# A change to a kernel

A Trainium2 kernel in raw Bass. Each change is traced through the code before it is run; then its result is given, and at the end why.

## The inputs

From the reference program:

~~~python
D_MODEL = 1024
BATCH = 1
SEQ = 512
DEPTH = 2
DEC_BATCH = 1
DEC_SEQ = 64
PAST_LEN = 256
CHUNK = 64
N_A = DEPTH // 2
N_B = DEPTH - N_A
A_HEADS = 16
Q_LORA = 384
KV_LORA = 256
NOPE_DIM = 64
ROPE_DIM = 32
V_DIM = 64
QK_DIM = NOPE_DIM + ROPE_DIM
ROPE_THETA = 10000.0
Q_BLOCK = 128
B_HEADS = 16
B_HEAD_DIM = D_MODEL // B_HEADS
LEFT_CHUNKS = 8
B_WINDOW = LEFT_CHUNKS * CHUNK
REL_CLIP = 128
P_HEADS = 8
N_KEYS = 128
N_EXPERTS = N_KEYS * N_KEYS
P_DKEY = 128
P_HALF = P_DKEY // 2
P_TOPK = 16
PEER_BLOCK = 128
NEG = -1e30
kernel_name = "yoco_mla_band_peer_stream_step"
_drawn_inputs = setup_inputs
def setup_inputs(seed: int = 0) -> dict:
    key = jax.random.key(seed)
    ks = iter(jax.random.split(key, 48))
    def nrm(shape, scale):
        return jax.random.normal(next(ks), shape, jnp.float32) * scale
    def gain(shape):
        return 1.0 + nrm(shape, 0.05)
    D = D_MODEL
    b_cache = min(B_WINDOW, PAST_LEN)
    return {
        "x_prompt": nrm((BATCH, SEQ, D), 1.0),
        "x_sample": nrm((DEC_BATCH, DEC_SEQ, D), 1.0),
        "c_prompt": nrm((BATCH, D), 1.0),
        "c_sample": nrm((DEC_BATCH, D), 1.0),
        "cache_a_ckv": nrm((N_A, DEC_BATCH, PAST_LEN, KV_LORA), 1.0),
        "cache_a_krope": nrm((N_A, DEC_BATCH, PAST_LEN, ROPE_DIM), 1.0),
        "cache_b_k": nrm((DEC_BATCH, b_cache, B_HEADS, B_HEAD_DIM), 1.0),
        "cache_b_v": nrm((DEC_BATCH, b_cache, B_HEADS, B_HEAD_DIM), 1.0),
        "ada_w": nrm((DEPTH, D, 6 * D), 0.5 * D ** -0.5),
        "ada_b": nrm((DEPTH, 6 * D), 0.02),
        "norm_mix_w": gain((DEPTH, D)),
        "norm_ffn_w": gain((DEPTH, D)),
        "a_w_in": nrm((N_A, D, Q_LORA + KV_LORA + ROPE_DIM), D ** -0.5),
        "a_q_lora_norm": gain((N_A, Q_LORA)),
        "a_kv_lora_norm": gain((N_A, KV_LORA)),
        "a_w_uq": nrm((N_A, Q_LORA, A_HEADS * QK_DIM), Q_LORA ** -0.5),
        "a_w_ukv": nrm((N_A, KV_LORA, A_HEADS * (NOPE_DIM + V_DIM)), KV_LORA ** -0.5),
        "a_q_norm": gain((N_A, QK_DIM)),
        "a_k_norm": gain((N_A, QK_DIM)),
        "a_w_o": nrm((N_A, A_HEADS * V_DIM, D), (A_HEADS * V_DIM) ** -0.5),
        "kv_ada_w": nrm((D, 2 * D), 0.5 * D ** -0.5),
        "kv_ada_b": nrm((2 * D,), 0.02),
        "kv_norm_w": gain((D,)),
        "b_w_kv": nrm((D, 2 * B_HEADS * B_HEAD_DIM), D ** -0.5),
        "b_k_norm": gain((B_HEAD_DIM,)),
        "b_w_q": nrm((N_B, D, B_HEADS * B_HEAD_DIM), D ** -0.5),
        "b_q_norm": gain((N_B, B_HEAD_DIM)),
        "b_rel_bias": nrm((N_B, B_HEADS, 2 * REL_CLIP + 1), 0.5),
        "b_w_o": nrm((N_B, B_HEADS * B_HEAD_DIM, D), (B_HEADS * B_HEAD_DIM) ** -0.5),
        "p_w_q": nrm((DEPTH, D, P_HEADS * P_DKEY), D ** -0.5),
        "p_subkeys": nrm((DEPTH, P_HEADS, 2, N_KEYS, P_HALF), P_HALF ** -0.5),
        "p_u": nrm((DEPTH, N_EXPERTS, D), D ** -0.5),
        "p_v": nrm((DEPTH, N_EXPERTS, D), P_HEADS ** -0.5),
    }
def setup_inputs(seed=0):
    import zlib
    import numpy as np
    out = dict(_drawn_inputs(seed))
    spreads = {}
    factors = {'cache_a_krope': 3.75,
     'norm_ffn_w': 2.802,
     'a_q_lora_norm': 8.0,
     'a_q_norm': 8.0,
     'a_k_norm': 8.0,
     'b_q_norm': 8.0,
     'b_rel_bias': 2.943}
    for name, (base, spread) in spreads.items():
        noise = np.random.default_rng([zlib.crc32(name.encode()), seed]).standard_normal(out[name].shape)
        drawn = base * np.exp(spread * noise) if base else spread * noise
        out[name] = __import__('jax').numpy.asarray(drawn.astype(out[name].dtype))
    for name, factor in factors.items():
        out[name] = (out[name] * factor).astype(out[name].dtype)
    return out
~~~

## The kernel

This version passes the check below. Parts that the changes do not touch are left out, as marked.

~~~python
from contextlib import ExitStack
import numpy as np
import concourse.bass as bass
from concourse import mybir
F32 = mybir.dt.float32
U32 = mybir.dt.uint32
ALU = mybir.AluOpType
ACT = mybir.ActivationFunctionType
AX = mybir.AxisListType
D = 1024
C = D // 128
SEQ = 512
DEC = 64
PAST = 256
CHUNK = 64
HEADS = 16
Q_LORA = 384
KV_LORA = 256
NOPE = 64
ROPE = 32
HALF = ROPE // 2
QK = NOPE + ROPE
VD = 64
LAT = Q_LORA + KV_LORA + ROPE
BD = 64
REL = 128
PH = 8
NKEYS = 128
TOPK = 16
NEG = -1e30
LOWEST = -3.0e38
AT_SQUARES, AT_NORM, AT_TURN, AT_GAIN = 6, 8, 10, 12
EPS = 1e-6
TILES = 5
PT = SEQ // 128
ROWS = [128] * PT + [DEC]
MODS = 14
ADA_BLOCK = 512
ADA_BLOCKS = MODS * D // ADA_BLOCK
ADA_GROUPS = ADA_BLOCKS // 4
EARLY = 3
LATE = EARLY + 2
RAMP = ["ll" + "AAAlAAlAAA" + "BBBBlBBlBB" + "lClClClClCl", "aal" * 8 + "aaaaa", "ssssLssLL",
        "ccpccpl" * 4 + "e" + "ccpccpl" * 3 + "cpcpl" + "cp" * 5 + "e" + "cp" * 3,
        "bddp" * 9 + "bbdd" * 6 + "t" + "rdrdr" + "d" * 13 + "rrr", "kdh" * 17 + "f" + "kdhkdhhh"]
U_SLOTS = 4
V_SLOTS = 8
STRIDE = 32
WINDOW = 64
EXPERTS = PH * TOPK
COLS = [EXPERTS] * PT + [EXPERTS // 2]
FIRST = 4
STRIP = 512
WIDE, NARROW = 4, 4
CANDIDATES = WIDE * TOPK + (TOPK - WIDE) * NARROW
ORDER = [PT] + list(range(PT))
# ... lines 57 to 62 stand in the diff
    return 0 if t < PT else 1
def build(nc, a, o):
    ctx = ExitStack()
    with ctx:
        def sb(name, n, parts=128, dt=F32):
            return ctx.enter_context(nc.sbuf_tensor(name, [parts, n], dt))
        sem_names = {}
        def sem(name):
            if name not in sem_names:
                sem_names[name] = ctx.enter_context(nc.semaphore(name))
            return sem_names[name]
        X = sb("X", TILES * D)
        G = sb("G", 2 * D)
        A = sb("A", 43936)
        ident = sb("ident", 128)
        eps = sb("eps", 1)
        rope = sb("rope", PT * ROPE)
        rows_r = sb("rows_r", Q_LORA + KV_LORA)
        qkw = sb("qkw", 2 * QK)
        modT = sb("modT", 2 * MODS * C)
        normw = sb("normw", 5 * C)
        gain = sb("gain", 2 * 5 * C)
        iota = sb("iota", TOPK)
        masks = sb("masks", 128 + CHUNK)
        stat = sb("stat", 112)
        cs = sb("cs", 32 * C)
        head_gain = sb("head_gain", 2)
        cT = sb("cT", 3 * 2 * C)
        P = ctx.enter_context(nc.psum_tensor("P", [128, 8, 512], F32))
        xt = [X[:, t * D:(t + 1) * D] for t in range(TILES)]
        G_mix, G_ffn = G[:, 0:D], G[:, D:2 * D]
        def chunks(at):
            return A[:, at:at + D].rearrange("p (c n) -> p c n", c=C)
        def matrix(at, n, c):
            return A[:, at:at + c * n].rearrange("p (c n) -> p c n", c=c)
        u_slot = [A[:, D * b:D * (b + 1)] for b in range(U_SLOTS)]
        v_slot = [A[:, D * b:D * (b + 1)] for b in range(U_SLOTS, U_SLOTS + V_SLOTS)]
        spread = A[:, 12288:14368]
        spread_at = A[:, 12288:14336].rearrange("p (i x) -> p i x", x=STRIDE)
        w_pq = matrix(14368, D, C)
        ringA = [A[:, 22560 + 1792 * b:24352 + 1792 * b] for b in range(2)]
        ringB = [A[:, 22560 + 1152 * b:23712 + 1152 * b] for b in range(2)]
        strips = [A[:, at:at + STRIP] for at in (24864, 24864 + STRIP, 38688, 38688 + STRIP)]
        probs = [A[:, 26144 + 512 * b:26656 + 512 * b] for b in range(2)]
        probT = [A[:, 27168 + 512 * b:27680 + 512 * b].rearrange("p (b n) -> p b n", n=128) for b in range(2)]
        turner = [A[:, 28192 + 128 * b:28320 + 128 * b] for b in range(2)]
        w_o = [A[:, 28448 + D * b:28448 + D * (b + 1)] for b in range(2)]
        oT = chunks(30496)
        qTp = oT
        xn = A[:, 31520:32544]
        hT = chunks(32544)
# ... lines 114 to 168 left out
        for stage in range(UNITS - 1):
            norms.append((f"ffn{(stage + 1) // TILES}", ORDER[(stage + 1) % TILES]))
            if MIDDLE <= stage < MIDDLE + TILES:
                norms.append(("mid", ORDER[stage - MIDDLE]))
        norm_at = {x: i for i, x in enumerate(norms)}
        NORM_BANK = {"ffn0": 0, "mid": 0, "ffn1": 0}
        KEYS_A = [("past", 0), ("past", 1), ("new", PT)] + [("new", t) for t in range(PT)]
# ... lines 176 to 183 left out
        for n in range(EARLY, len(KEYS_A)):
# ... lines 185 to 195 left out
            if ahead < TILES:
                uses += parts("latT", ahead, 2)
            uses += parts("keysT", n, 4)
        uses += parts("qT", TILES - 1, 4)
        banks, before = {}, {}
        for i, x in enumerate(uses):
            banks[x] = i % 6 if i < sample_uses else 6 + i % 2
            before[x] = [y for y in uses[:i] if banks[y] == banks[x]][-1:]
        def bank_of(*use):
            return banks[use]
        def emptied(kind, i, x):
            if kind == "xn":
                return ("half_modulated", i + 1) if x == 0 else ("hT_ready", norm_at["mix0", ORDER[i]] + 1)
            name, parts = {"keys": ("k_copied", 2), "values": ("v_copied", 2), "lat": ("lat_copied", 2), "latT": ("latents_copied", 2),
                           "q": ("q_copied", 4), "qT": ("qT_copied", 4), "keysT": ("keysT_copied", 4)}[kind]
            return name, parts * i + x + 1
        def scratch(name, *shape):
            return nc.dram_tensor(name, shape, F32).ap()
        mod_dram = scratch("mod_scratch", 2, MODS, D)
        qA_dram = scratch("qA_scratch", TILES, HEADS, QK, 128)
        kA_dram = [scratch("kAp_scratch", HEADS, QK, SEQ), scratch("kAs_scratch", HEADS, QK, PAST + DEC)]
        vA_dram = [scratch("vAp_scratch", C, 128, PT, 128), scratch("vAs_scratch", C, 128, 3, 128)]
        qB_dram = scratch("qB_scratch", TILES, C, 128, 128)
        kB_dram = [scratch("kBp_scratch", C, 128, SEQ), scratch("kBs_scratch", C, 128, DEC)]
        vB_dram = [scratch("vBp_scratch", C, 128, PT, 128), scratch("vBs_scratch", C, DEC, 128)]
        def unit(layer, k):
            return layer * TILES + k
        def place(u):
            return u // TILES, u % TILES
        def mods_of(lo, hi):
            if lo < 1:
                return first_mods
            if lo < EARLY:
                return early_mods[:, ADA_BLOCK * (lo - 1):ADA_BLOCK * (hi - 1)]
            if lo < LATE:
                return late_mods[:, ADA_BLOCK * (lo - EARLY):ADA_BLOCK * (hi - EARLY)]
            return early_mods[:, ADA_BLOCK * (lo - LATE):ADA_BLOCK * (hi - LATE)]
        def mods_bank(g):
            return 6 + g % 2 if g < LATE else g - 3
        def piece_slot(p):
            slots = [q % 3 if q < 9 else 1 + (q + 1) % 2 if q < 4 * LATE else 3 + q % 2 for q in range(p + 1)]
            return ada_w[slots[p]], f"ada_w{slots[p]}_loaded", 16 * slots.count(slots[p])
        def ada_b(lo, hi, q):
            return a["ada_b"].rearrange("(g q n) -> q g n", q=4, n=ADA_BLOCK)[q][lo:hi]
        def mod_rows(lo, hi, q):
            return mod_dram.rearrange("s j n -> s (j n)").rearrange("s (g q n) -> s q g n", q=4, n=ADA_BLOCK)[:, q, lo:hi, :]
        def piece_rows(p):
            g, c = p // 4, 2 * ADA_BLOCK * (p % 4)
            return a["ada_w"][4 * g:4 * g + 4].rearrange("b p n -> p b n")[:, :, c:c + 2 * ADA_BLOCK]
        def has_middle(stage):
# ... lines 246 to 255 stand in the diff
            return 1 if u >= ALONE else ROWS[ORDER[u % TILES]] // STRIDE
        def added_at(u, rows=0):
            return sum(ROWS[ORDER[i % TILES]] // together(i) for i in range(u)) + (rows // together(u) if rows else 0)
        def v_at(u):
            return sum(ROWS[ORDER[i % TILES]] for i in range(u))
        def row_slot(u, i):
            at = v_at(u) + i
            if u < UNITS - 1:
                return v_slot[at % V_SLOTS], f"v{at % V_SLOTS}_gathered", 16 * (at // V_SLOTS + 1)
            b, turn = i % (V_SLOTS + U_SLOTS), i // (V_SLOTS + U_SLOTS)
            if b < V_SLOTS:
                return v_slot[b], f"v{b}_gathered", 16 * (v_at(u) // V_SLOTS + turn + 1)
            return u_slot[b - V_SLOTS], f"u{b - V_SLOTS}_gathered", 16 * (u_at(UNITS) // U_SLOTS + turn + 1)
        def keys_loaded(pair):
            return 16 * sum(3 if p // C == 5 and ORDER[0] == PT else 2 for p in range(pair % 2, pair + 1, 2))
        def values_loaded(pair):
            return 16 * sum(1 if ORDER[p // C % TILES] < PT else 2 for p in range(pair % 2, pair + 1, 2))
        def keys_of(t):
            return 128 * (t + 1) if t < PT else PAST + DEC
        def blocks_of(t):
            n = keys_of(t)
            return [min(128, n - s) for s in range(0, n, 128)]
        class Chain:
            def __init__(self, eng, name):
                self.eng, self.sem, self.n = eng, sem(name), 0
            def __call__(self, ins):
                self.n += 1
                ins.then_inc(self.sem, 1)
                self.eng.wait_ge(self.sem, self.n)
        def pull(side, n=1):
            for _ in range(n):
                next(side, None)
        block = ctx.enter_context(nc.Block())
        @block.sync
        def _(sp):
            def load(dst, src, name, **kw):
                sp.dma_start(dst, src, **kw).then_inc(sem(name), 16)
            def rows_of(t):
                return slice(t * 128, (t + 1) * 128)
            def biases_of_mods(lo, hi, name):
                for q in range(4):
                    load(mods_of(lo, hi)[32 * q:32 * q + 2, :].rearrange("s (g n) -> s g n", n=ADA_BLOCK),
                         ada_b(lo, hi, q).partition_broadcast(2), name)
            def pass_mods(lo, hi, name):
                sp.wait_ge(sem("mods_summed"), hi)
                for q in range(4):
                    load(mod_rows(lo, hi, q), mods_of(lo, hi)[32 * q:32 * q + 2, :].rearrange("s (g n) -> s g n", n=ADA_BLOCK), f"{name}_stored")
                sp.wait_ge(sem(f"{name}_stored"), 16 * 4)
                for s in range(2):
                    load(modTv[:, s, 2 * lo:2 * hi, :], mod_dram[s, 2 * lo:2 * hi, :].rearrange("j (p c) -> p j c", c=C), f"{name}_loaded")
# ... lines 306 to 327 left out
            def attention(layer, k):
# ... lines 329 to 349 left out
                def values(g):
# ... lines 351 to 360 left out
                    elif t < PT:
# ... lines 362 to 391 left out
            def rows_of_selection():
                sp.wait_ge(sem("values_summed"), HEADS)
                for c in range(C):
                    if c == 3:
                        sp.wait_ge(sem("out_chunks"), C)
                    elif c >= 4:
# ... lines 398 to 440 left out
            for u in range(1, UNITS):
                layer, k = place(u)
# ... lines 443 to 463 left out
                elif u == 2:
                    projections_stored(len(KEYS_A))
                    sp.wait_ge(sem("lat_stored"), 32 * TILES)
                    sp.wait_ge(sem("q_turned"), 4 * TILES)
                    sp.wait_ge(sem("keys_turned"), 4 * len(KEYS_A))
# ... lines 469 to 480 left out
        def _(pe):
# ... lines 482 to 508 left out
            def block_rows(n):
                kind, k = KEYS_A[n]
# ... lines 511 to 529 left out
            def multiply_values(n, half):
# ... lines 531 to 533 left out
                ins.then_inc(sem("v_multiplied"), 1)
# ... lines 535 to 562 left out
            def multiply_queries(i, x):
# ... lines 564 to 569 left out
                ins.then_inc(sem("q_multiplied"), 1)
            def turn_heads(kind, x, rows, r, b, name):
                for h in range(4):
                    ins = pe.transpose(P[0:QK, b, h * 128:h * 128 + r], rows.rearrange("p (h e) -> p h e", h=HEADS)[0:r, 4 * x + h, :], ident[0:r, 0:r])
# ... lines 574 to 582 left out
            def project(n):
# ... lines 584 to 613 left out
                if n == len(KEYS_A) - 1:
# ... lines 615 to 711 left out
            def select(layer, k):
                t, u = ORDER[k], unit(layer, k)
                if u:
                    pe.wait_ge(sem("expertsT_ready"), u)
# ... lines 716 to 756 left out
            def turn_experts(layer, k):
                t, u = ORDER[k], unit(layer, k)
                pe.wait_ge(sem("experts_chosen"), 2 * u + 2)
                pe.wait_ge(sem("mixed"), min(u + 2, UNITS))
# ... lines 761 to 777 left out
            def add_values(layer, k, m):
# ... lines 779 to 782 left out
                for first in range(0, js, n):
                    for j in range(first, first + n):
                        _, name, count = row_slot(u, m * js + j)
                        pe.wait_ge(sem(name), count)
                    for b in range(2):
                        for j in range(first, first + n):
                            row, _, _ = row_slot(u, m * js + j)
                            w = STRIDE * ((m * js + j) % WINDOW) + STRIDE - 1 - m
                            ins = pe.matmul(Y[32 * j:32 * j + 32, b, :], spread[:, w:w + STRIDE], row[:, 512 * b:512 * b + 512],
# ... lines 792 to 819 left out
            def project_rest():
                for n in range(EARLY, len(KEYS_A)):
# ... lines 822 to 828 left out
            for part in RAMP:
                for x in part:
                    pull(steps.get(x, iter(())))
            pe.wait_ge(sem("qT_copied"), 4 * TILES)
            pe.wait_ge(sem("keysT_copied"), 4 * len(KEYS_A))
            for stage in range(UNITS + 1):
                ready = select(*place(stage + 1)) if stage + 1 < UNITS else iter(())
                between = middle(stage - MIDDLE) if has_middle(stage) else iter(())
                heads = attention(*place(stage + 2)) if stage + 2 < UNITS else iter(())
                if stage == 0:
                    continue
                if stage:
                    u = stage - 1
                    turn_weights(*place(u))
                    if u:
                        pe.wait_ge(sem("experts_added"), u)
                    for m in range(STRIDE):
                        add_values(*place(u), m)
                        if stage == 1 and m == 8:
                            turn_experts(0, 1)
                        if 8 <= m < 14 if stage == 1 else 1 <= m < 7:
                            pull(ready)
                        if m in (7, 14, 16):
                            pull(between)
                        elif 8 <= m < 14:
                            pull(between, 4)
                        pull(heads, pulls(stage, m))
                for left in (ready, between, heads):
                    for _ in left:
                        pass
                if stage + 1 < UNITS:
                    turn_experts(*place(stage + 1))
        @block.scalar
        def _(act):
# ... lines 863 to 882 left out
            def block(n):
                kind, k = KEYS_A[n]
                return (0, k) if kind == "new" and k < PT else (1, k if kind == "past" else 2)
            def block_rows(n):
                kind, k = KEYS_A[n]
# ... lines 888 to 904 left out
            def copy_values(n):
# ... lines 906 to 908 left out
                for half in range(2):
                    act.wait_ge(sem("v_multiplied"), 2 * n + half + 1)
# ... lines 911 to 962 left out
            def copy_latents(i):
                r = ROWS[ORDER[i]]
                if i >= 2:
                    act.wait_ge(sem("v_multiplied"), 2 * (i + 1))
                    act.wait_ge(sem("q_multiplied"), 4 * (i - 1))
# ... lines 968 to 971 left out
            def copy_raw_queries(i, x):
                r = ROWS[ORDER[i]]
                act.wait_ge(sem("q_multiplied"), 4 * i + x + 1)
# ... lines 975 to 1000 left out
            def project(n):
# ... lines 1002 to 1037 left out
                if n == len(KEYS_A) - 1:
# ... lines 1039 to 1100 left out
            def select(layer, k):
# ... lines 1102 to 1107 left out
                if u == 1:
                    act.wait_ge(sem("kA0_stored"), 16 * len(KEYS_A))
# ... lines 1110 to 1148 left out
            def place_row(u):
                act.wait_ge(sem("dots_done"), u_at(u))
                act.wait_ge(sem("mixed"), UNITS)
# ... lines 1152 to 1160 left out
                act.wait_ge(sem("bk_squares_summed"), i + 1)
                act.activation(stat[0:r, 48:64], stat[0:r, 32:48], ACT.Sqrt, scale=1.0 / BD, bias=eps[0:r, :]).then_inc(sem("bk_rms"), 1)
                act.wait_ge(sem("mid_chunks"), 3 * C * i + 2 * C)
                for b in range(2):
                    ins = act.copy(vst[0:r, 512 * b:512 * b + 512], P[0:r, 4 + b, :])
                ins.then_inc(sem("bv_copied"), 1)
            def middle_query_squares(i):
                r = ROWS[ORDER[i]]
                act.wait_ge(sem("mid_chunks"), 3 * C * i + 3 * C)
                for b in range(2):
                    ins = act.activation(xn[0:r, 512 * b:512 * b + 512], P[0:r, 2 + b, :], ACT.Square)
                ins.then_inc(sem("bq_squared"), 1)
                act.wait_ge(sem("bq_squares_summed"), i + 1)
                act.activation(stat[0:r, 80:96], stat[0:r, 64:80], ACT.Sqrt, scale=1.0 / BD, bias=eps[0:r, :]).then_inc(sem("bq_rms"), 1)
            def middle_turns(i):
                r = ROWS[ORDER[i]]
                act.wait_ge(sem("bk_turned"), i + 1)
                for b in range(2):
                    ins = act.copy(kTst[:, 4 * b:4 * b + 4, 0:r], P[:, b, :].rearrange("p (c n) -> p c n", c=4)[:, :, 0:r])
                ins.then_inc(sem("bkT_copied"), 1)
                act.wait_ge(sem("bq_turned"), i + 1)
                for b in range(2):
                    ins = act.copy(qTst[:, 4 * b:4 * b + 4, 0:r], P[:, 2 + b, :].rearrange("p (c n) -> p c n", c=4)[:, :, 0:r])
                ins.then_inc(sem("bqT_copied"), 1)
            def project_rest():
                for n in range(EARLY, len(KEYS_A)):
                    yield from project(n)
            def choose_exps(k):
                for group in range(2):
                    choose_exp(0, k, group)
                    yield
            steps = {"A": project(0), "B": project(1), "C": project_sample(), "L": latents_of_first_tile(), "a": attention(0, 0), "s": select(0, 0), "p": project_rest(), "e": choose_exps(0), "b": attention(0, 1),
                     "r": select(0, 1), "f": choose_exps(1), "h": attention(0, 2)}
            for part in RAMP:
                for x in part:
                    pull(steps.get(x, iter(())))
            for stage in range(1, UNITS):
                weigh(*place(stage - 1))
                if stage >= PLACED:
                    place_row(stage)
                if stage + 1 < UNITS:
                    chosen_unit = place(stage + 1)
                    heads = attention(*place(stage + 2)) if stage + 2 < UNITS else iter(())
                    if stage == 1:
                        choose_exp(0, 1, 1)
                    for _ in select(*chosen_unit):
                        pass
                    if has_middle(stage):
                        middle_keys(stage - MIDDLE)
                        middle_query_squares(stage - MIDDLE)
                        choose_exp(*chosen_unit, 0)
# ... lines 1212 to 1220 stand in the diff
            weigh(*place(UNITS - 1))
        @block.vector
        def _(dve):
            step = Chain(dve, "dve_steps")
            row_sum = stat[:, 96:112]
            def bc(ap, shape):
                return ap.to_broadcast(shape)
            def divide(kind, t):
                r, i = ROWS[t], norm_at[kind, t]
                dve.wait_ge(sem("rms_ready"), i + 1)
                step(dve.reciprocal(stat[0:r, 6:7], stat[0:r, 1:2]))
                dve.tensor_scalar(xn[0:r, :], xt[t][0:r, :], stat[0:r, 6:7], None, ALU.mult).then_inc(sem("xn_ready"), 1)
            def modulate(kind, t, dst):
                r, s, b0 = ROWS[t], seq_of(t), NORM_BANK[kind if kind in NORM_BANK else "mid"]
                for c in range(C):
                    ins = dve.tensor_scalar(dst[:, c, 0:r], P[:, b0 + c // 4, (c % 4) * 128:(c % 4) * 128 + r],
                                            gainv[:, s, NORM[kind], c:c + 1], modTv[:, s, SHIFT[kind], c:c + 1], ALU.mult, ALU.add)
                return ins
            def turned(kind, t):
                dve.wait_ge(sem("xn_turned"), norm_at[kind, t] + 1)
            def rotate(x, r, tile):
                x1, x2 = x[0:r, :, NOPE:NOPE + HALF], x[0:r, :, NOPE + HALF:QK]
                tab = rope[0:r, tile * ROPE:(tile + 1) * ROPE]
                cos, sin = (bc(tab[:, i * HALF:(i + 1) * HALF].unsqueeze(1), [r, HEADS, HALF]) for i in range(2))
                p = [T1[0:r, 1024 + 256 * i:1280 + 256 * i].rearrange("p (h e) -> p h e", h=HEADS) for i in range(4)]
                dve.tensor_tensor(p[0], x1, cos, ALU.mult)
                dve.tensor_tensor(p[1], x2, sin, ALU.mult)
                dve.tensor_tensor(p[2], x2, cos, ALU.mult)
                step(dve.tensor_tensor(p[3], x1, sin, ALU.mult))
                dve.tensor_tensor(x1, p[0], p[1], ALU.subtract)
                return dve.tensor_tensor(x2, p[2], p[3], ALU.add)
            dve.memset(eps[:, :], EPS).then_inc(sem("eps_ready"), 1)
            dve.wait_ge(sem("c_exp"), 1)
            step(dve.tensor_scalar(cT[:, 2 * C:4 * C], cT[:, 2 * C:4 * C], 1.0, None, ALU.add))
            step(dve.reciprocal(cT[:, 2 * C:4 * C], cT[:, 2 * C:4 * C]))
            dve.wait_ge(sem("cleared"), 1)
            dve.tensor_tensor(csT[:, :, 0:2], cT[:, 0:2 * C].rearrange("p (s c) -> p c s", s=2),
                              cT[:, 2 * C:4 * C].rearrange("p (s c) -> p c s", s=2), ALU.mult).then_inc(sem("c_ready"), 1)
            def sum_mods(g):
                if g < LATE:
                    dve.wait_ge(sem("biases_loaded"), 16 * 4 * (1 if g < 1 else 3))
                else:
                    dve.wait_ge(sem("last_biases_loaded"), 16 * 4)
                dve.wait_ge(sem("ada_used"), 4 * (g + 1))
                dve.tensor_tensor(mods_of(g, g + 1), P[:, mods_bank(g), :], mods_of(g, g + 1), ALU.add).then_inc(sem("mods_summed"), 1)
            def gains(kinds, name, turns=1):
                dve.wait_ge(sem(name), 16 * 2 * turns)
                for kind in kinds:
                    for s in range(2):
                        ins = dve.scalar_tensor_tensor(gainv[:, s, NORM[kind], :], modTv[:, s, SCALE[kind], :], 1.0, normv[:, NORM[kind], :], ALU.add, ALU.mult)
                return ins
            def sum_key_squares(n):
                kind, k = KEYS_A[n]
# ... lines 1274 to 1282 left out
            def norm_keys(n):
                kind, k = KEYS_A[n]
# ... lines 1285 to 1322 left out
            def project(n):
# ... lines 1324 to 1346 left out
                if n == len(KEYS_A) - 1:
# ... lines 1348 to 1365 left out
            def attention(layer, k):
# ... lines 1367 to 1394 left out
                for _ in range(3):
# ... lines 1396 to 1521 left out
            def list_rows(layer, k):
# ... lines 1523 to 1530 left out
                ins.then_inc(sem("expertsT_ready"), 1)
# ... lines 1532 to 1536 left out
            def spread_weights(layer, k):
                t, u = ORDER[k], unit(layer, k)
                dve.wait_ge(sem("weights_turned"), u + 1)
                if u == 0:
                    dve.wait_ge(sem("spread_zeroed"), 1)
# ... lines 1542 to 1585 left out
                if i == 0:
                    dve.wait_ge(sem("bqk_loaded"), 16)
                    step(dve.tensor_scalar(rows_r[:, 0:BD], rows_r[:, 0:BD], float(BD) ** -0.5, None, ALU.mult))
                divide("mid", t)
                yield
                turned("mid", t)
                dve.wait_ge(sem("key_scores_ready"), i + MIDDLE + 2)
                modulate("kv", t, h_kv)
                yield
                modulate("mix1", t, h_q).then_inc(sem("hT_ready"), 1)
                yield
                yield from head_norm(r, i, "bk", 0, 32, kn_b, rows_r[:, BD:2 * BD])
                yield from head_norm(r, i, "bq", 2, 64, qn_b, rows_r[:, 0:BD])
            def project_rest():
                for n in range(EARLY, len(KEYS_A)):
                    yield from project(n)
            def all_mods_summed():
                for p in range(4 * ADA_GROUPS):
                    if p % 4 == 3:
                        sum_mods(p // 4)
                    yield
            def rows_of_experts():
                list_rows(0, 0)
                yield
            def prepare_first():
                step(gains(("ffn0",), "mods1_loaded"))
                yield from prepare(0, 0)
            def first_dots():
                for j in range(COLS[ORDER[0]]):
                    dot(0, 0, j)
                    yield
            steps = {"l": all_mods_summed(), "A": project(0), "B": project(1), "C": project_sample(), "L": latents_of_first_tile(),
                     "a": attention(0, 0), "s": prepare_first(), "p": project_rest(), "c": choose(0, 0),
                     "b": attention(0, 1), "t": rows_of_experts(), "r": prepare(0, 1), "d": first_dots(), "k": choose(0, 1), "h": attention(0, 2)}
            for part in RAMP:
                for x in part:
                    pull(steps.get(x, iter(())))
            for stage in range(1, UNITS):
                layer, k = place(stage)
                ready = prepare(*place(stage + 1)) if stage + 1 < UNITS else iter(())
                between = middle(stage - MIDDLE) if has_middle(stage) else iter(())
                picks = choose(*place(stage + 1)) if stage + 1 < UNITS else iter(())
                heads = attention(*place(stage + 2)) if stage + 2 < UNITS else iter(())
                n, e = COLS[ORDER[k]], 0
                if stage == 2:
                    step(gains(("mix1", "ffn1", "kv"), "mods2_loaded", 2))
                for j in range(n):
                    dot(layer, k, j)
                    if j == (36 if stage == 1 else 0):
                        list_rows(layer, k)
                    if j == 0:
# ... lines 1637 to 1658 stand in the diff
            weigh(*place(UNITS - 1))
            spread_weights(*place(UNITS - 1))
            add_experts(*place(UNITS - 2))
            for piece in (2, 3):
                spread_piece(*place(UNITS - 1), piece)
            add_experts(*place(UNITS - 1))
        @block.gpsimd
        def _(pool):
            def gather_u(layer, k, j):
                u = unit(layer, k)
                at = u_at(u) + j
                if at >= U_SLOTS:
                    pool.wait_ge(sem("dots_done"), at - U_SLOTS + 1)
                table = a[f"uv{layer}"].rearrange("e (x n) -> (e x) n", x=2)
                pool.indirect_dma_start(u_slot[at % U_SLOTS], None, table,
                                        bass.IndirectOffsetOnAxis(ap=expert[u % 2][:, j:j + 1], axis=0)).then_inc(sem(f"u{at % U_SLOTS}_gathered"), 16)
            def gather_v(layer, k, i):
                t, u = ORDER[k], unit(layer, k)
                js = ROWS[t] // STRIDE
                n = STRIDE * (i % js) + i // js
                row, name, _ = row_slot(u, i)
                if u == UNITS - 1 and i >= V_SLOTS + U_SLOTS:
                    pool.wait_ge(sem("values_added"), added_at(u) + (i - V_SLOTS - U_SLOTS) // together(u) + 1)
                elif u == UNITS - 1 and i >= V_SLOTS:
                    pool.wait_ge(sem("dots_done"), u_at(u + 1))
                elif i >= V_SLOTS:
                    pool.wait_ge(sem("values_added"), added_at(u) + (i - V_SLOTS) // together(u) + 1)
                elif u:
                    before = ROWS[ORDER[(u - 1) % TILES]]
                    pool.wait_ge(sem("values_added"), added_at(u - 1) + (before + i - V_SLOTS) // together(u - 1) + 1)
                table = a[f"uv{layer}"].rearrange("e (x n) -> (e x) n", x=2)
                pool.indirect_dma_start(row, None, table,
                                        bass.IndirectOffsetOnAxis(ap=expertT[u % 3][:, n:n + 1], axis=0)).then_inc(sem(name), 16)
            pool.memset(csT, 0.0).then_inc(sem("cleared"), 1)
            pool.memset(first_mods, 0.0).then_inc(sem("cleared"), 1)
            pool.memset(early_mods, 0.0).then_inc(sem("cleared"), 1)
            pool.memset(late_mods, 0.0).then_inc(sem("cleared"), 1)
            def load(dst, src, name):
                pool.dma_start(dst, src).then_inc(sem(name), 16)
            def store_mods(lo, hi, name):
                pool.wait_ge(sem("mods_summed"), hi)
                for q in range(4):
                    load(mod_rows(lo, hi, q), mods_of(lo, hi)[32 * q:32 * q + 2, :].rearrange("s (g n) -> s g n", n=ADA_BLOCK), f"{name}_stored")
            def load_mods(lo, hi, name, turn=1):
                pool.wait_ge(sem(f"{name}_stored"), 16 * 4 * turn)
                for s in range(2):
                    load(modTv[:, s, 2 * lo:2 * hi, :], mod_dram[s, 2 * lo:2 * hi, :].rearrange("j (p c) -> p j c", c=C), f"{name}_loaded")
            def load_piece(p):
                slot, name, _ = piece_slot(p)
                load(slot, piece_rows(p), name)
            def store_latents(i):
                t = ORDER[i]
                r = ROWS[t]
                pool.wait_ge(sem("latents_normed"), i + 1)
                ckv, kr = (o["ckv_p"][128 * t:128 * t + 128, :], o["kr_p"][128 * t:128 * t + 128, :]) if t < PT else (o["ckv_s"], o["kr_s"])
                pool.dma_start(ckv, lat[0:r, Q_LORA:Q_LORA + KV_LORA]).then_inc(sem("lat_stored"), 16)
                pool.dma_start(kr, lat[0:r, 640:672]).then_inc(sem("lat_stored"), 16)
            for p in range(4 * LATE):
                if p == 4:
                    pool.wait_ge(sem("w_in_loaded"), 16)
                if p >= 3:
                    pool.wait_ge(sem("ada_used"), p - 2 if p < 9 else p - 1)
                if p == 12:
                    pool.wait_ge(sem("keys0_loaded"), keys_loaded(0))
                load_piece(p)
                if p == 13:
                    store_mods(1, EARLY, "mods1")
                elif p == 14:
                    load_mods(1, EARLY, "mods1")
                    load(G_mix, mod_dram[1, GATE["mix0"], :].partition_broadcast(128), "first_gate_loaded")
            store_latents(0)
            store_mods(EARLY, LATE, "mods2")
            load_mods(EARLY, LATE, "mods2")
            store_latents(1)
            pool.wait_ge(sem("mixed"), 1)
            for q in range(4):
                load(mods_of(LATE, ADA_GROUPS)[32 * q:32 * q + 2, :].rearrange("s (g n) -> s g n", n=ADA_BLOCK),
                     ada_b(LATE, ADA_GROUPS, q).partition_broadcast(2), "last_biases_loaded")
            pool.wait_ge(sem("key_scores_ready"), 1)
            for p in range(4 * LATE, 4 * ADA_GROUPS):
                if p >= 4 * LATE + 2:
                    pool.wait_ge(sem("ada_used"), p - 1)
                if p in (4 * LATE + 3, 4 * LATE + 7):
                    store_latents(p // 4 - LATE + 2)
                load_piece(p)
            store_mods(LATE, ADA_GROUPS, "mods2")
# ... lines 1745 to 1750 stand in the diff
                for j in range(max(us, vs)):
                    for i in range(us * j // max(us, vs), us * (j + 1) // max(us, vs)):
# ... lines 1753 to 1766 stand in the diff
    build(nc, ins, outs)
def kernel(x_prompt, x_sample, c_prompt, c_sample, cache_a_ckv, cache_a_krope, cache_b_k, cache_b_v,
           ada_w, ada_b, norm_mix_w, norm_ffn_w, a_w_in, a_q_lora_norm, a_kv_lora_norm, a_w_uq, a_w_ukv,
           a_q_norm, a_k_norm, a_w_o, kv_ada_w, kv_ada_b, kv_norm_w, b_w_kv, b_k_norm, b_w_q, b_q_norm,
           b_rel_bias, b_w_o, p_w_q, p_subkeys, p_u, p_v):
    import concourse.bacc as bacc
    from concourse.bass_utils import run_bass_kernel_spmd
    f = lambda x: np.ascontiguousarray(np.asarray(x))
    pos = np.arange(SEQ, dtype=np.float32)
    freqs = (np.float32(10000.0) ** (-np.arange(HALF, dtype=np.float32) / HALF)).astype(np.float32)
    ang = pos[:, None] * freqs[None, :]
    rope = np.concatenate([np.cos(ang), np.sin(ang)], axis=1).astype(np.float32)
    rope = rope.reshape(PT, 128, ROPE).transpose(1, 0, 2).reshape(128, PT * ROPE)
    masks = np.zeros((128, 128 + CHUNK), np.float32)
    masks[0, 0:CHUNK] = 1.0
    masks[0, 128:] = NEG
    ada = np.concatenate([f(ada_w)[0], f(ada_w)[1], f(kv_ada_w)], axis=1)
    ada = ada.reshape(128, C, ADA_BLOCKS, ADA_BLOCK).transpose(2, 0, 1, 3).reshape(ADA_BLOCKS, 128, C * ADA_BLOCK)
    ukv = f(a_w_ukv)[0].reshape(KV_LORA, HEADS, 2, 64).transpose(0, 2, 1, 3).reshape(KV_LORA, 2 * D)
    rel = f(b_rel_bias)[0]
    ext = np.concatenate([np.repeat(rel[:, 256:257], 384, axis=1), rel[:, 255:0:-1], rel[:, 0:1]], axis=1)
    strips = np.stack([ext[:, 127 - q:127 - q + STRIP] for q in range(128)], axis=1)
    strips[:, 0:CHUNK, STRIP - CHUNK:] = NEG
    arrays = {
        "xp": f(x_prompt)[0], "xs": f(x_sample)[0], "c": np.concatenate([f(c_prompt), f(c_sample)], axis=0),
        "ada_w": ada, "ada_b": np.concatenate([f(ada_b)[0], f(ada_b)[1], f(kv_ada_b)]),
        "norms": np.concatenate([f(norm_mix_w), f(norm_ffn_w), f(kv_norm_w)[None]], axis=0),
        "lora": np.concatenate([f(a_q_lora_norm)[0], f(a_kv_lora_norm)[0]]),
        "qkw": np.concatenate([f(a_q_norm)[0], f(a_k_norm)[0]]),
        "bqk": np.concatenate([f(b_q_norm)[0], f(b_k_norm)]),
        "w_in": f(a_w_in)[0], "w_uq": f(a_w_uq)[0], "w_ukv": ukv, "w_oA": f(a_w_o)[0],
        "past_ckvT": f(cache_a_ckv)[0, 0].T, "past_kr": f(cache_a_krope)[0, 0],
        "past_k": f(cache_b_k)[0].reshape(PAST, D), "past_v": f(cache_b_v)[0].reshape(PAST, D),
        "past_kT": f(cache_b_k)[0].reshape(PAST, D).T,
        "w_kv": f(b_w_kv), "w_q": f(b_w_q)[0], "w_oB": f(b_w_o)[0], "p_w_q": f(p_w_q),
        "bias_strips": strips,
        "skT": f(p_subkeys).transpose(0, 2, 4, 1, 3).reshape(2, 128, PH, NKEYS),
        "uv0": np.concatenate([f(p_u)[0], f(p_v)[0]], axis=1), "uv1": np.concatenate([f(p_u)[1], f(p_v)[1]], axis=1),
        "ident": np.eye(128, dtype=np.float32), "iota": np.tile(np.arange(TOPK, dtype=np.float32), (128, 1)),
        "rope": rope, "masks": masks,
    }
    arrays = {k: np.ascontiguousarray(v) for k, v in arrays.items()}
    shapes = {"y_p": (SEQ, D), "y_s": (DEC, D), "ckv_p": (SEQ, KV_LORA), "kr_p": (SEQ, ROPE), "bk_p": (SEQ, D), "bv_p": (SEQ, D),
              "ckv_s": (DEC, KV_LORA), "kr_s": (DEC, ROPE), "bk_s": (PAST, D), "bv_s": (PAST, D)}
    nc = bacc.Bacc("TRN2", target_bir_lowering=False, num_devices=1)
    program(nc, {k: v.shape for k, v in arrays.items()}, shapes)
    res = run_bass_kernel_spmd(nc, [{f"in_{k}": v for k, v in arrays.items()}], core_ids=[0]).results[0]
    g = {k: res[f"out_{k}"] for k in shapes}
    return (g["y_p"][None], g["y_s"][None], g["ckv_p"][None, None], g["kr_p"][None, None],
            g["bk_p"].reshape(1, SEQ, HEADS, BD), g["bv_p"].reshape(1, SEQ, HEADS, BD),
            g["ckv_s"][None, None], g["kr_s"][None, None],
            g["bk_s"].reshape(1, PAST, HEADS, BD), g["bv_s"].reshape(1, PAST, HEADS, BD))
~~~

## The check

Each version is built for the chip and then run in the instruction-level simulator with its race detector on. The run must end, and the outputs must be finite and agree with the reference within bounds. A version can fail by a data race, a semaphore race, a deadlock, NaN or inf, wrong values, a read of memory that it has not written, or a refusal by the build. The simulator fills memory that was never written with NaN and refuses most reads of bytes that still belong to an earlier tile.

## Change 1, to the kernel above

~~~diff
--- before.py
+++ after.py
@@ -57,6 +57,7 @@
 GATES = [0, 1, 1, 1, 1, 2, 3, 3, 3, 3]
 UNITS = 2 * TILES
 MIDDLE = 3
+LAG = 4
 PLACED = UNITS - 2
 ALONE = UNITS - 3
 def seq_of(t):
@@ -246,10 +247,10 @@
             return MIDDLE <= stage < MIDDLE + TILES
         def pulls(stage, m):
             if stage == 1:
-                return (m - 13) * 7 // 6 - (m - 14) * 7 // 6 if m >= 14 else 0
+                return (m - 13) * 20 // 16 - (m - 14) * 20 // 16 if m >= 14 else 0
             if not has_middle(stage):
                 return 1 if m >= 8 else 0
-            return (m - 17) * 3 // 2 - (m - 18) * 3 // 2 if m >= 18 else 0
+            return (m - 17) * 20 // 12 - (m - 18) * 20 // 12 if m >= 18 else 0
         def u_at(u):
             return sum(COLS[ORDER[i % TILES]] for i in range(u))
         def together(u):
@@ -1212,9 +1213,9 @@
                         middle_turns(stage - MIDDLE)
                         pull(heads, 12)
                     else:
-                        pull(heads, 8 if stage else 4)
+                        pull(heads, 7)
                         choose_exp(*chosen_unit, 0)
-                        pull(heads, 9 if stage else 7)
+                        pull(heads, 9)
                     choose_exp(*chosen_unit, 1)
                     for _ in heads:
                         pass
@@ -1637,22 +1638,22 @@
                         weigh(*place(stage - 1))
                     elif j == 2:
                         spread_weights(*place(stage - 1))
-                    elif j == 3 and stage >= 2:
+                    elif j == LAG + 2 and stage >= 2:
                         add_experts(*place(stage - 2))
                     while e < EXPERTS * (j + 1) // n:
                         e += 1
                         if stage == 1 and 6 <= e < 25:
                             pull(steps["k"])
-                        if e in ((32, 38) if stage == 1 else (5, 9)):
+                        if e in ((32, 42) if stage == 1 else (5, 14)):
                             pull(ready)
-                        elif e in (24, 29, 32, 47, 51, 63, 66):
+                        elif e in (24, 38, 40, 51, 55, 67, 70):
                             pull(between)
                         elif e in (54, 88) and ROWS[ORDER[(stage - 1) % TILES]] == 128:
                             spread_piece(*place(stage - 1), 2 if e == 54 else 3)
                         if e >= 62 and e % 3 if stage == 1 else e > 30 and e % 12 in (0, 2, 5, 7, 10):
                             pull(picks)
-                        if e % 4 == 2 and e >= 6:
-                            pull(heads, pulls(stage, e // 4 - 1))
+                        if e % 4 == 2 and e >= 6 + LAG:
+                            pull(heads, pulls(stage, (e - LAG) // 4 - 1))
                 for left in (ready, between, picks, heads):
                     for _ in left:
                         pass
@@ -1745,6 +1746,17 @@
             store_latents(4)
             load_mods(LATE, ADA_GROUPS, "mods2", 2)
             pool.wait_ge(sem("latents_multiplied"), 2 * TILES)
+            def value_rows():
+                for u in range(UNITS):
+                    pool.wait_ge(sem("expertsT_ready"), u + 1)
+                    if u == 0:
+                        pool.wait_ge(sem("q_multiplied"), 4 * TILES)
+                        pool.wait_ge(sem("v_multiplied"), 2 * len(KEYS_A))
+                        pool.memset(spread, 0.0).then_inc(sem("spread_zeroed"), 1)
+                    for i in range(ROWS[ORDER[u % TILES]]):
+                        gather_v(*place(u), i)
+                        yield
+            rows, late = value_rows(), [0] * LAG
             for stage in range(UNITS + 1):
                 us = COLS[ORDER[stage % TILES]] if stage < UNITS else 0
                 vs = ROWS[ORDER[(stage - 1) % TILES]] if stage else 0
@@ -1753,14 +1765,10 @@
                         if i in (0, us // 2):
                             pool.wait_ge(sem("experts_chosen"), 2 * stage + (1 if i == 0 else 2))
                         gather_u(*place(stage), i)
-                    for i in range(vs * j // max(us, vs), vs * (j + 1) // max(us, vs)):
-                        if i == 0:
-                            pool.wait_ge(sem("expertsT_ready"), stage)
-                        if i == 0 and stage == 1:
-                            pool.wait_ge(sem("q_multiplied"), 4 * TILES)
-                            pool.wait_ge(sem("v_multiplied"), 2 * len(KEYS_A))
-                            pool.memset(spread, 0.0).then_inc(sem("spread_zeroed"), 1)
-                        gather_v(*place(stage - 1), i)
+                    late.append(vs * (j + 1) // max(us, vs) - vs * j // max(us, vs))
+                    pull(rows, late.pop(0))
+            for _ in rows:
+                pass
 def program(nc, ins, outs):
     ins = {k: nc.dram_tensor(f"in_{k}", v, F32, kind="ExternalInput").ap() for k, v in ins.items()}
     outs = {k: nc.dram_tensor(f"out_{k}", v, F32, kind="ExternalOutput").ap() for k, v in outs.items()}
~~~

### Trace

1. The diff, in its order.
   - `LAG = 4` is a new constant.
   - `pulls` gets new rates for stage 1 and for the middle stages; PE and the vector queue both use it.
   - Scalar's head pulls in stages without a middle go from 8 and 9 to 7 and 9.
   - Vector: `add_experts` moves from j 3 to j 6. `ready` pulls move to 32, 42 (stage 1) and 5, 14. `between` pulls move to 24, 38, 40, 51, 55, 67, 70. Head pulls shift by `LAG`.
   - Pool: value gathers come from a generator `value_rows` and are issued four slots late. The `expertsT_ready`, `q_multiplied` and `v_multiplied` waits and the `spread` memset move with them.
   - No buffer, bank, shape or semaphore name is new.

2. Pool counts. `late` starts as four zeros, and each slot appends one count and pops the oldest. Stage 0 has `vs`=0, so it appends zeros. Stage 1 has us=128, vs=64, giving one row in each odd slot. Slots 0..127 pop the counts of slots 0..123, which is 62 rows; rows 62 and 63 follow in stage 2, slots 0..3. Unit 1 then starts at slot 4 of stage 2. Stage 10 leaves four counts, and `for _ in rows: pass` drains them. Every row is issued once, in the old order, so the `row_slot` indices and thresholds still match.

3. Can the four-slot carry deadlock at a stage boundary? Slots 0..3 of stage s+1 issue u gathers behind `pool.wait_ge(sem("dots_done"), at - U_SLOTS + 1)`. For j=3 this asks for u_at(s+1), the dots of stage s only. They also ask for `experts_chosen` 2(s+1)+1, which comes from vector's `picks` in stage s. PE with 124 rows of 128 has finished m ≤ 30 (four rows per m). Vector's last in-loop head pull is e=126, with m=(122)//4-1=29. The drain order is `(ready, between, picks, heads)`, so picks end before any head needing m=31. Pool then passes slots 0..3, and m=31 runs. The cycle does not form.

4. General supply for n=128: after e dots Pool reaches slot e+3, so it has issued the rows of slots 0..e-1, and PE can finish m ≤ e/4-1 (previously e/4). A head pull at e uses m=(e-4)//4-1, for example e=10 gives m 0 with 1 available and e=82 gives 18 with 19 available. There is one m to spare.

5. Start of the next stage. `list_rows` at j=0 needs PE's `turn_experts`, which follows m=31 of the previous PE iteration. One dot allows slots up to 4, and slots 0..3 suffice. `weigh` (j=0) and `spread_weights` (j=2) come later. `spread_weights` waits `weights_turned`, u+1, which PE issues after m=31 of the preceding unit, so the window columns 60..63 that rows 124..127 still read are not overwritten early. `add_experts` at j=6 has seven dots, slots up to 10. PE's `experts_added` wait holds m=0; Pool needs PE only from row 8, at slot 12. That closes.

6. Stage 1, where rows come at half rate. `spread_weights` at j=2 waits `spread_zeroed`. The memset is in the first `next`, at slot 5 (the count of slot 1). Three dots allow slots up to 6, so it runs. `list_rows` at j=36 needs `turn_experts(0, 1)` at m=8, which needs 18 rows. With 37 dots, slots reach 40, popping counts 0..36, and 64*37//128=18. This is met exactly, without a row to spare.

7. The other stage 1 pulls. `ready` at 42 has 21 rows, m ≤ 9, and PE's first `ready` pull is at m=8. PE's last one is m=13, needing 28 rows, e=56, before the picks at 62. Spread memset waits: `q_multiplied` and `v_multiplied` stay before the memset, and it still precedes the first row.

8. Middle stages, PE `between` after m 7, 8..13, 14, 16. The pull at 38 allows m 8, 40 allows 9, 51 allows 11, 55 allows 12, 67 allows 15, 70 allows 16. The last four equal the supply of the old 47, 51, 63, 66. The `ready` pull at 14 allows m 2, with PE's first pull at m=1.

9. The pull at 24 is unmoved: supply falls from m 6 to m 5. What does it need? `middle` starts with `divide("mid", t)`, waiting `rms_ready` from scalar; `turned` comes only at the second pull, at 38. Scalar's `select` drains before `middle_keys`, and PE's six `ready` pulls end at m=6. Whether scalar's norm for mid waits on that last pull lies in left-out lines. The printed `dve.wait_ge(sem("key_scores_ready"), i + MIDDLE + 2)` is in the second step, so the first step waits for no scores. Nothing printed makes it fail.

10. Stages 5 and 6. In stage 5 u rows fall in odd slots. After d dots the blocked slot is 2(d+4)+1, so the rows issued are at least 2d+5, more than step 4 gives. e=10 occurs before `add_experts` at j=6, but `pulls` is 0 below m=18. In stage 6 rows are half as many per slot and PE needs two per m, the same ratio as step 4.

11. Scalar order against picks. RAMP shows 16 choose pulls before the first `e` and 35 before the second. In stage 2, pick 17 falls at e=70 with seven heads done by e=66 (scalar takes 7), and pick 35 at e=113 with 18 done (scalar needs 16). Stage 1 at e=113 has 12*20//16=15 against 16; the old pair was 15 against 17, so the distance shrinks. Before group 0 it is 6 against 7, where the old was 7 against 8. The middle has 13 against 12. No ordering is worse.

12. Memory. `expertT[u % 3]`: unit s-1 is read until stage s+1 slot 3, and `list_rows` of unit s+2 comes in stage s+2, behind PE's use of those rows. `spread_piece` at 54 and 88 needs m 7 and m 15 consumed; heads and `between` allow at least m 12 and m 20. The row slots keep their `values_added` waits. For unit 9, rows 8..11 still wait for all dots. Semaphores per slot keep one order of increments. The Trainium skill's DMA page says only the completion count shows data landed; PE waits it per row.

13. Weighing. No race or uninitialised read appears. The riskiest access is the deferred value gather around the stage 1 `list_rows`, closed by the 18 rows of step 6, and at stage boundaries by `at - U_SLOTS + 1` with `LAG` equal to `U_SLOTS`. The remaining doubt is a deadlock at the unmoved pull at 24. The forecast is a pass.

Verdict before the run: it passes the check (chance of passing: 77 in 100).

### Result

The version deadlocked.

~~~text
DeadlockException: Deadlock detected!
simulate(): machine quiescent with 9 timeline(s) still parked — deadlock:
  Core 0: PE waits for DVE, DVE waits for PL, PL waits for PE.
  Core 0: PE is stuck at I-5760 (EventSemaphore, just before kernel.py:792): experts_added (Sem145) is 3 and must be >= 4. DVE I-16164 (TensorTensor, kernel.py:1568) would add 1, but comes 4 instructions after I-16159, where DVE is stuck; 6 more instructions would add to it.
  Core 0: DVE is stuck at I-16159 (CustomDveAnt, kernel.py:1521): u2_gathered (Sem220) is 2320 and must be >= 2336. PL I-23666 (DMACopy, kernel.py:1674) would add 16, but comes 3 instructions after I-23661, where PL is stuck; 152 more instructions would add to it.
  Core 0: PL is stuck at I-23661 (RegisterMove, just before kernel.py:1691): values_added (Sem208) is 128 and must be >= 129. PE I-5770 (Matmult, kernel.py:792) would add 1, but comes 10 instructions after I-5760, where PE is stuck; 479 more instructions would add to it.
  Core 0: SP is stuck at I-742 (DMACopy, kernel.py:293): mid_chunks (Sem147) is 48 and must be >= 49. PE I-5945 (Matmult, kernel.py:807) would add 1, but comes 161 instructions after I-5760, where PE is stuck; 71 more instructions would add to it.
  Core 0: ACT is stuck at I-10826 (TensorCopy, kernel.py:1113): h_turned_back (Sem192) is 
~~~

## Trying a fix

Stage 5 has 64 dots against 128 value rows. PE waits for `experts_added` 4. DVE waits for `u2_gathered` 2336, the 146th gather of that slot: at=582, unit 5, j=6. PL waits for `values_added` 129, `added_at(4)` + 1, for value row 8. Lagged by four, row 8 stands in slot 12; u row 6 stands behind it in slot 13. But `dot` 6 precedes `add_experts` at `j == LAG + 2`, and PE adds nothing of unit 4 before that. The old j 3 had u row 3 in slot 7, ahead of row 8 in slot 8. Four slots are only two dots here, so j 5 is the limit; step 5 counted one slot per dot. The add must precede dot 6. Moving it to `LAG` keeps every gather lagged. The pulls counted by e scale with the slots.

~~~diff
--- before.py
+++ after.py
@@ -1639,5 +1639,5 @@
                     elif j == 2:
                         spread_weights(*place(stage - 1))
-                    elif j == LAG + 2 and stage >= 2:
+                    elif j == LAG and stage >= 2:
                         add_experts(*place(stage - 2))
                     while e < EXPERTS * (j + 1) // n:
~~~

Dot 4 needs u row 4 in slot 9, before row 8 in slot 12, so `add_experts` frees PE with one dot to spare. Its own rows end in slots 0..3, already passed for `weights_turned` at j 2, so the earlier place starves nothing. Stages of 128 dots gain room. The risk is a hidden fault after stage 5: the half-rate stage 6, or the left-out waits behind the moved pulls. Chance of passing: 86 in 100.

The patched version passed the check.

The run confirms that `add_experts` before dot 6 breaks the cycle, and shows no further fault behind it; the patched version was not run on a chip. The patch cures the fault and keeps the lagged gathers and moved pulls. It gives up two dots of the delay of `add_experts` in every stage from 2 on, also in those of 128 dots. By the count, j 3 or 5 would also do.

## Why change 1 failed

The deciding rule comes from the code and the message: a wait holds back everything behind it on its queue. Before the change, the last u row that the vector queue needed before `add_experts` stood ahead of the first value row that waited for PE's work on that same unit. These are real semaphore waits, so a chip would hang too; the Trainium skill's page on hangs lists unsatisfiable waits as a cause.

The trace in hindsight. Step 5 went wrong: "`add_experts` at j=6 has seven dots, slots up to 10 … Pool needs PE only from row 8, at slot 12. That closes." This equates dot number with slot number, which does not hold where `n` is 64 and `vs` is 128.

Step 10 reached stage 5, noted that u rows fall in odd slots, and still erred: "the rows issued are at least 2d+5" assumes that Pool never stops at `values_added`. After six dots it would give 17 rows, yet row 8 cannot be issued before PE's first group. The step looked only at the pulls and never placed `j == LAG + 2` among these slots. The printed ranges over `max(us, vs)`, `added_at`, the wait in `gather_v` and PE's `experts_added` wait pointed to it. The wait of `dot` on its u row and the increment of `experts_added` stand in left-out lines, and the message shows both.

The remaining doubt in steps 9 and 13, the pull at 24, was misplaced: the patched version leaves it where it was and passes. The riskiest access named in step 13 was not the fault either. Steps 2 and 6 hold in their counts.

To carry over. When a delay is written as a loop index and the two interleaved streams differ in rate from stage to stage, convert the index to slots for every stage size, and check that each wait on the producing queue up to that slot can be met before the delayed step runs.
